# A change to a kernel

A Trainium2 kernel in Tile. Each change is traced through the code before it is run; then its result is given, and at the end why.

## The inputs

From the reference program:

~~~python
D_MODEL = 2048
BATCH = 1
SEQ = 256
DEPTH = 2
CHUNK = 128
EPS = 1e-6
D_FF = 4 * D_MODEL
N_RET_LAYERS = (DEPTH + 1) // 2
N_MLSTM_LAYERS = DEPTH // 2
RET_HEADS = D_MODEL // 256
RET_DK = D_MODEL // RET_HEADS
RET_QK = RET_HEADS * RET_DK
RET_V = 2 * D_MODEL
RET_DV = RET_V // RET_HEADS
RET_IN = 2 * RET_QK + 2 * RET_V
ROPE_BASE = 10000.0
ML_HEADS = 8
ML_QK = D_MODEL // 2
ML_DQK = ML_QK // ML_HEADS
ML_V = D_MODEL
ML_DV = ML_V // ML_HEADS
ML_IN = 2 * ML_QK + 2 * ML_V + 2 * ML_HEADS
GATE_SOFTCAP = 15.0
kernel_name = "hybrid_retention_mlstm_sqrelu_sandwich"
_drawn_inputs = setup_inputs
def setup_inputs(seed: int = 0) -> dict:
    key = jax.random.key(seed)
    ks = jax.random.split(key, 12)
    f32 = jnp.float32
    x = jax.random.normal(ks[0], (BATCH, SEQ, D_MODEL), f32)
    positions = jnp.broadcast_to(jnp.arange(SEQ, dtype=jnp.int32), (BATCH, SEQ))
    norm_g = 1.0 + 0.05 * jax.random.normal(ks[1], (DEPTH, 4, D_MODEL), f32)
    ret_w_in = jax.random.normal(ks[2], (N_RET_LAYERS, D_MODEL, RET_IN), f32) * D_MODEL ** -0.5
    ret_w_out = jax.random.normal(ks[3], (N_RET_LAYERS, RET_V, D_MODEL), f32) * RET_V ** -0.5
    mlstm_w_in = jax.random.normal(ks[4], (N_MLSTM_LAYERS, D_MODEL, ML_IN), f32) * D_MODEL ** -0.5
    i_bias = 0.1 * jax.random.normal(ks[5], (N_MLSTM_LAYERS, ML_HEADS), f32)
    f_bias = jnp.linspace(3.0, 6.0, ML_HEADS, dtype=f32)[None, :] \
        + 0.1 * jax.random.normal(ks[6], (N_MLSTM_LAYERS, ML_HEADS), f32)
    mlstm_b_gate = jnp.concatenate([i_bias, f_bias], axis=-1)
    mlstm_norm_g = 1.0 + 0.05 * jax.random.normal(ks[7], (N_MLSTM_LAYERS, ML_V), f32)
    mlstm_w_out = jax.random.normal(ks[8], (N_MLSTM_LAYERS, ML_V, D_MODEL), f32) * ML_V ** -0.5
    mlp_w1 = jax.random.normal(ks[9], (DEPTH, D_MODEL, D_FF), f32) * D_MODEL ** -0.5
    mlp_w2 = jax.random.normal(ks[10], (DEPTH, D_FF, D_MODEL), f32) * D_FF ** -0.5
    return {"x": x, "positions": positions, "norm_g": norm_g,
            "ret_w_in": ret_w_in, "ret_w_out": ret_w_out,
            "mlstm_w_in": mlstm_w_in, "mlstm_b_gate": mlstm_b_gate,
            "mlstm_norm_g": mlstm_norm_g, "mlstm_w_out": mlstm_w_out,
            "mlp_w1": mlp_w1, "mlp_w2": mlp_w2}
def setup_inputs(seed=0):
    import zlib
    import numpy as np
    out = dict(_drawn_inputs(seed))
    spreads = {}
    factors = {}
    for name, (base, spread) in spreads.items():
        noise = np.random.default_rng([zlib.crc32(name.encode()), seed]).standard_normal(out[name].shape)
        drawn = base * np.exp(spread * noise) if base else spread * noise
        out[name] = jnp.asarray(drawn.astype(out[name].dtype))
    for name, factor in factors.items():
        out[name] = (out[name] * factor).astype(out[name].dtype)
    return out
~~~

## The kernel

This version passes the check below. Parts that the changes do not touch are left out, as marked.

~~~python
from contextlib import ExitStack
import numpy as np
import concourse.bass as bass
import concourse.tile as tile
from concourse import mybir
from concourse.masks import make_identity
from concourse._compat import with_exitstack
F32 = mybir.dt.float32
F32R = mybir.dt.float32r
BF16 = mybir.dt.bfloat16
I32 = mybir.dt.int32
AF = mybir.ActivationFunctionType
# ... lines 13 to 15 left out
P = 128
D = 2048
KT = D // P
S = 256
EPS = 1e-6
MAGIC = 12582912.0
TWO_PI = float(np.float32(2.0 * np.pi))
HALF = float(np.float32(0.49999997))
KA = 2
KB = 2 * KA
UN = 4 // KA
CE = KA * 512
# ... lines 28 to 33 stand in the diff
    parts, rest = [], 0.15915494309189533576888376337251436
    for _ in range(n):
        m, e = np.frexp(rest)
        p = np.ldexp(np.floor(m * 4096.0), int(e) - 12)
        parts.append(float(np.float32(p)))
# ... lines 39 to 46 stand in the diff
    work = ctx.enter_context(tc.tile_pool(name="work", bufs=1))
    small = ctx.enter_context(tc.tile_pool(name="small", bufs=3))
    dram = ctx.enter_context(tc.tile_pool(name="dram", bufs=1, space=bass.MemoryType.DRAM))
    psA = ctx.enter_context(tc.tile_pool(name="psA", bufs=4, space=PSUM))
    psB = ctx.enter_context(tc.tile_pool(name="psB", bufs=4, space=PSUM))
    ident = const.tile([P, P], F32, name="ident")
    make_identity(nc, ident)
    neg_half = const.tile([P, 4], F32, name="neg_half")
    nc.gpsimd.memset(neg_half, -0.5)
    x_sb = const.tile([P, 2, D], F32, name="x_sb")
    yacc = const.tile([P, 2, D], F32, name="yacc")
    hT = const.tile([P, KT, 2 * S], F32R, name="hT")
# ... lines 59 to 70 stand in the diff
        loads.append(load)
        if easy:
            easy_ids.add(len(loads) - 1)
        return len(loads) - 1
    def step(fn, *ids):
        steps.append((ids, fn))
    now = [0]
# ... lines 78 to 93 stand in the diff
        for i in range(KA):
            xh = xt[:, kt0 + i, t * P:(t + 1) * P]
            xl = xt[:, kt0 + i, S + t * P:S + (t + 1) * P]
            nc.tensor.matmul(ps, xh, wh[:, i], start=first and i == 0, stop=False)
            nc.tensor.matmul(ps, xh, wl[:, i], start=False, stop=False)
            nc.tensor.matmul(ps, xl, wh[:, i], start=False, stop=last and i == KA - 1)
    def mm_b(ps, xt, kt0, w, first, last):
        wh = w[0].rearrange("p (t c) -> p t c", c=256)
        wl = w[1].rearrange("p (t c) -> p t c", c=256)
        for i in range(KB):
            xh = xt[:, kt0 + i, 0:S]
            xl = xt[:, kt0 + i, S:2 * S]
            for j in range(2):
                sl = slice(j * P, (j + 1) * P)
                o = ps[j][:, 0:S]
                nc.tensor.matmul(o, wh[:, i, sl], xh, start=first and i == 0, stop=False)
                nc.tensor.matmul(o, wh[:, i, sl], xl, start=False, stop=False)
# ... lines 111 to 119 stand in the diff
                box[t] = acc_tile()
            mm_a(box[t], hT, KA * c, t, ws[0], c == 0, c == n - 1)
        if skew:
            for t in range(2):
                for c in range(n):
                    def go(ws, t=t, c=c):
                        part(t, c, ws)
                        if c == n - 1:
                            evac(box[t], t)
                    step(go, ids[c])
        else:
            for c in range(n):
                if before is not None:
                    step(lambda ws, c=c: before(c))
                def go(ws, c=c):
                    for t in range(2):
                        part(t, c, ws)
                    if c == n - 1:
# ... lines 138 to 146 stand in the diff
                if not box:
                    box.extend([acc_tile(), acc_tile()])
                mm_b(box, hT, KB * c, ws[0], c == 0, c == n - 1)
                if c == n - 1:
                    evac([b[:, 0:S] for b in box])
# ... lines 152 to 162 stand in the diff
                        if c == 0:
                            box[t] = acc_tile()
                        mm_a(box[t], z, KA * c, t, ws[0], c == 0, c == UN - 1)
                    if c < UN - 1:
                        return
                    for t in range(2):
                        dst = yacc[:, t, nb * 512:(nb + 1) * 512]
                        if first:
                            nc.scalar.copy(dst, box[t])
                        else:
                            nc.vector.tensor_tensor(dst, box[t], dst, op=ALU.add)
# ... lines 174 to 181 stand in the diff
                for c in range(UN):
                    def go(ws, t=t, nb=nb, c=c):
                        z = zt()
                        if t == 0 and nb == 0 and c == 0:
                            load_rows(state, layer, which)
                        if nb == 0 and c == 0:
                            state["ss"] = small.tile([P, 4], F32, tag="ss", name="ss")
                        if c == 0:
                            state["ps"] = acc_tile()
                        ps = state["ps"]
                        mm_a(ps, z, KA * c, t, ws[0], c == 0, c == UN - 1)
                        if c < UN - 1:
                            return
                        y = yacc[:, t, nb * 512:(nb + 1) * 512]
                        nc.vector.tensor_tensor(y, ps, y, op=ALU.add)
                        g = state["rows"][nb // 2][:, (nb % 2) * 512:(nb % 2 + 1) * 512]
                        ss = state["ss"][:, nb:nb + 1]
                        if nb < 3:
                            later(1, lambda: (square_sum(y, ss),
                                              nc.gpsimd.tensor_tensor(y, y, g, op=ALU.mult)))
                        else:
                            square_sum(y, ss)
                            r = rstd_of(state["ss"], D)
                            nc.vector.tensor_tensor(y, y, g, op=ALU.mult)
                            residual(t, r, gcol, final)
                    step(go, ids[nb][c])
    def load_rows(state, layer, which):
        rows = []
        for i, tag in enumerate(("va", "vb")):
            r = work.tile([P, 1028], F32, tag=tag, name="rows")
            nc.gpsimd.dma_start(
                out=r[:, 0:1024],
                in_=grows[layer:layer + 1, which, i * 1024:(i + 1) * 1024].partition_broadcast(P))
            rows.append(r)
        state["rows"] = rows
    def square_sum(src, acc):
        junk = work.tile([P, 512], BF16, tag="rc", name="junk")
        nc.scalar.activation(junk[:, 0:src.shape[-1]], src, AF.Square, accum_out=acc)
    def rstd_many(ss, n, k):
        m = small.tile([P, k], F32, tag="mm", name="mm")
        nc.vector.tensor_scalar(m, ss, 1.0 / n, EPS, op0=ALU.mult, op1=ALU.add)
        r = small.tile([P, k], F32, tag="rm", name="rm")
        nc.gpsimd.tensor_tensor(r, m, neg_half[:, 0:k], op=ALU.pow)
        return r
    def rstd_of(ss, n, parts=4, out=None):
        v = small.tile([P, 1], F32, tag="v", name="v")
        if parts > 1:
            nc.vector.tensor_reduce(v, ss, axis=AX.X, op=ALU.add)
            ss = v
        m = small.tile([P, 1], F32, tag="m", name="m")
        nc.vector.tensor_scalar(m, ss, 1.0 / n, EPS, op0=ALU.mult, op1=ALU.add)
        if out is None:
            out = small.tile([P, 1], F32, tag="r", name="r")
        nc.gpsimd.tensor_tensor(out, m, neg_half[:, 0:1], op=ALU.pow)
        return out
# ... lines 237 to 248 stand in the diff
        later(delays[4], lambda: norm(t))
    def turn_x(t, nb, gcol):
        transpose_split(x_sb[:, t, nb * 512:(nb + 1) * 512], hT, 4 * nb, t, gcol)
    def norm(t):
        ss = small.tile([P, 4], F32, tag="ss2", name="ss2")
        for nb in range(4):
            later(nb, lambda nb=nb: square_sum(x_sb[:, t, nb * 512:(nb + 1) * 512], ss[:, nb:nb + 1]))
        def finish():
            rstd_of(ss, D, out=rs[:, t, 0:1])
            nc.gpsimd.tensor_scalar(rs[:, t, 1:2], rs[:, t, 0:1], 0.5, None, op0=ALU.mult)
        later(5, finish)
    def row_scale():
        ps = psB.tile([P, S], F32, tag="b", name="rr")
        for t in range(2):
            nc.tensor.matmul(ps[:, t * P:(t + 1) * P], rs[:, t, 0:1].broadcast_to([P, P]), ident,
                             start=True, stop=True)
        nc.scalar.copy(rrow, ps)
    def transpose_split(src, dst, kt0, t, gcol=None):
        ps = psB.tile([P, 4, P], F32, tag="b", name="tr")
        for i in range(4):
            nc.tensor.transpose(ps[:, i, :], src[:, i * P:(i + 1) * P], ident)
        hs = slice(t * P, (t + 1) * P)
        ls = slice(S + t * P, S + (t + 1) * P)
        if gcol is None:
            h = dst[:, kt0:kt0 + 4, hs]
            nc.scalar.copy(h, ps)
            nc.vector.tensor_tensor(dst[:, kt0:kt0 + 4, ls], ps, h.bitcast(F32), op=ALU.subtract)
        else:
            for i in range(4):
                nc.scalar.mul(dst[:, kt0 + i, hs], ps[:, i, :], gcol[:, kt0 + i:kt0 + i + 1])
            for i in range(4):
                h = dst[:, kt0 + i, hs]
                g = gcol[:, kt0 + i:kt0 + i + 1]
                nc.vector.scalar_tensor_tensor(dst[:, kt0 + i, ls], ps[:, i, :], g, h.bitcast(F32),
                                               op0=ALU.mult, op1=ALU.subtract)
    def z_tile():
        return work.tile([P, 4, 2 * S], F32R, tag="zT", name="zT", bufs=2)
    cos = const.tile([P, S], F32, name="cos")
    sin = const.tile([P, S], F32, name="sin")
    inv = small.tile([P, 1], F32, tag="inv", name="inv", bufs=1)
    nc.gpsimd.dma_start(out=inv, in_=inv_freq)
    pos_i = work.tile([P, S], I32, tag="z", name="pos_i", bufs=2)
    nc.gpsimd.dma_start(out=pos_i, in_=positions.partition_broadcast(P))
    def make_rotary():
        def tmp(nm):
            tag = {"ang": "s0", "al": "s2", "acc": "s3", "rnd": "rc", "frac": "rs"}[nm]
            return work.tile([P, S], F32, tag=tag, name=nm)
        ang = tmp("ang")
        nc.vector.tensor_copy(ang, pos_i)
        nc.vector.tensor_scalar(ang, ang, inv, None, op0=ALU.mult)
        ahr = work.tile([P, S], F32R, tag="s1", name="ahr")
        nc.vector.tensor_copy(ahr, ang)
        ah = ahr.bitcast(F32)
        al = tmp("al")
        nc.vector.tensor_tensor(al, ang, ah, op=ALU.subtract)
        p = inv_two_pi_parts(5)
        acc = tmp("acc")
        rnd = tmp("rnd")
        nc.vector.tensor_scalar(acc, ah, p[4], None, op0=ALU.mult)
        for src, c in ((al, p[3]), (ah, p[3]), (al, p[2])):
            nc.vector.scalar_tensor_tensor(acc, src, c, acc, op0=ALU.mult, op1=ALU.add)
        frac = tmp("frac")
        def fold(src, c):
            nc.vector.tensor_scalar(rnd, src, c, MAGIC, op0=ALU.mult, op1=ALU.add)
            nc.vector.tensor_scalar(rnd, rnd, MAGIC, None, op0=ALU.subtract)
            nc.vector.scalar_tensor_tensor(frac, src, c, rnd, op0=ALU.mult, op1=ALU.subtract)
            nc.vector.tensor_tensor(acc, acc, frac, op=ALU.add)
        def angle(dst, shift):
            if shift:
                nc.vector.tensor_scalar(acc, acc, shift, None, op0=ALU.add)
            nc.vector.tensor_scalar(rnd, acc, MAGIC, None, op0=ALU.add)
            nc.vector.tensor_scalar(rnd, rnd, MAGIC, None, op0=ALU.subtract)
            nc.vector.tensor_tensor(frac, acc, rnd, op=ALU.subtract)
            nc.vector.tensor_scalar(frac, frac, HALF, -HALF, op0=ALU.min, op1=ALU.max)
            nc.scalar.activation(dst, frac, AF.Sin, scale=TWO_PI)
        for n, (src, c) in enumerate(((ah, p[2]), (al, p[1]), (ah, p[1]), (al, p[0]), (ah, p[0]))):
            later(2 + n, lambda src=src, c=c: fold(src, c))
        later(8, lambda: angle(sin, 0.0))
        later(9, lambda: angle(cos, 0.25))
        later(10, scale_rotary)
    def scale_rotary():
        row_scale()
        nc.vector.tensor_tensor(cos, cos, rrow, op=ALU.mult)
        nc.vector.tensor_tensor(sin, sin, rrow, op=ALU.mult)
    def spread(scores, values, turn, last):
        def go():
            values()
            later(4, lambda: turn(0))
            later(5 if last else 6, lambda: turn(1))
        return {0: scores, 2: go} if last else [scores, go]
    def retention_phase(layer):
        live = [dict() for _ in range(RH)]
        def v_evac(h):
            def go(ps, t):
                if t == 0:
                    live[h]["v"] = work.tile([P, 1028], F32, tag="va", name="v")
                nc.scalar.mul(live[h]["v"][:, t * 512:(t + 1) * 512], ps, rs[:, t, 0:1])
            return go
        def g_evac(h):
            def go(ps, t):
                if t == 0:
                    live[h]["g"] = work.tile([P, 1028], F32, tag="vb", name="g")
                nc.scalar.activation(live[h]["g"][:, t * 512:(t + 1) * 512], ps, AF.Silu,
                                     scale=rs[:, t, 0:1])
            return go
        def qk_evac(h, nm, scale):
            def go(ps):
                a = work.tile([P, 2, S], F32, tag="rc", name="rc")
                b = work.tile([P, 2, S], F32, tag="rs", name="rs")
                for j in range(2):
                    for dst, f in ((a, cos), (b, sin)):
                        if scale == 1.0:
                            nc.vector.tensor_tensor(dst[:, j], ps[j], f, op=ALU.mult)
                        else:
                            nc.vector.scalar_tensor_tensor(dst[:, j], ps[j], scale, f,
                                                           op0=ALU.mult, op1=ALU.mult)
                r = work.tile([P, 2, S], F32, tag=nm, name=nm, bufs=2)
                nc.gpsimd.tensor_tensor(r[:, 0, :], a[:, 0, :], b[:, 1, :], op=ALU.subtract)
                nc.gpsimd.tensor_tensor(r[:, 1, :], a[:, 1, :], b[:, 0, :], op=ALU.add)
                live[h][nm] = r
                if nm == "q":
                    dc = work.tile([P, 384], F32, tag="w", name="dc", bufs=2)
                    nc.gpsimd.dma_start(out=dc, in_=decay[h])
                    live[h]["dc"] = dc
            return go
        def attn(h, last=False):
            L = live[h]
            def scores():
                ps = psB.tile([P, 384], F32, tag="b", name="sc")
                for m, n0, n1, c0 in ((0, 0, 256, 0), (1, 128, 256, 256)):
                    for d in range(2):
                        nc.tensor.matmul(ps[:, c0:c0 + n1 - n0], L["k"][:, d, m * P:(m + 1) * P],
                                         L["q"][:, d, n0:n1], start=d == 0, stop=d == 1)
                pt = work.tile([P, 384], F32, tag="pt", name="pt", bufs=2)
                nc.vector.tensor_tensor(pt, ps, L["dc"], op=ALU.mult)
                L["pt"] = pt
            def values():
# ... lines 386 to 399 left out
                def scale():
                    L["z"] = []
                    for t in range(2):
                        z = work.tile([P, 512], F32, tag="z", name="z", bufs=2)
                        nc.vector.tensor_scalar(z, pv[t], mv[:, t, 0:1], r[:, t:t + 1],
                                                op0=ALU.subtract, op1=ALU.mult)
                        nc.vector.tensor_tensor(z, z, L["g"][:, t * 512:(t + 1) * 512], op=ALU.mult)
                        L["z"].append(z)
                later(1, scale)
            def turn(t):
                if t == 0:
                    L["zT"] = z_tile()
# ... lines 412 to 430 stand in the diff
        for h in range(1, RH):
            in_qk(h, attn(h - 1))
# ... lines 433 to 464 stand in the diff
                    if c == 0:
                        box.append(acc_tile()[:, 0:S])
                    wh = ws[0][0].rearrange("p (t c) -> p t c", c=P)
                    wl = ws[0][1].rearrange("p (t c) -> p t c", c=P)
                    for i in range(KG):
                        xh, xl = hT[:, KG * c + i, 0:S], hT[:, KG * c + i, S:2 * S]
                        first, last = c + i == 0, c == n - 1 and i == KG - 1
                        nc.tensor.matmul(box[0], wh[:, i], xh, start=first, stop=False)
                        nc.tensor.matmul(box[0], wh[:, i], xl, start=False, stop=False)
                        nc.tensor.matmul(box[0], wl[:, i], xh, start=False, stop=last)
                    if c == n - 1:
                        gate_math(box[0])
                if c == n - 1:
                    step(lambda ws: row_scale())
                step(go, chunk(load(c)))
        def gate_math(ps):
            tags = {"e": "s0", "u": "s1", "d": "s2", "ln": "s3", "ig": "rc", "fg": "rs", "M": "s1",
                    "bc": "s2", "a": "s0", "mo": "s3", "ab": "rs"}
            def t8(nm):
                return work.tile([P, S], F32, tag=tags[nm], name=nm)[0:8]
            one8 = work.tile([P, P], F32, tag="z", name="one8", bufs=2)[0:8]
            nc.gpsimd.memset(one8, 1.0)
            b15 = small.tile([8, 2], F32, tag="b15", name="b15", bufs=1)
            nc.vector.tensor_scalar(b15, bg_sb, 1.0 / 15.0, None, op0=ALU.mult)
            ig, fg = t8("ig"), t8("fg")
            raw = work.tile([P, S], F32, tag="s0", name="graw")
            nc.vector.tensor_tensor(raw[0:40], ps[0:40], rrow[0:40], op=ALU.mult)
            nc.scalar.activation(ig, raw[0:8, :], AF.Tanh, bias=b15[:, 0:1], scale=1.0 / 15.0)
            nc.scalar.activation(fg, raw[32:40, :], AF.Tanh, bias=b15[:, 1:2], scale=1.0 / 15.0)
            nc.vector.tensor_scalar(ig, ig, 15.0, None, op0=ALU.mult)
            nc.vector.tensor_scalar(fg, fg, 15.0, None, op0=ALU.mult)
            e, u, d = t8("e"), t8("u"), t8("d")
            nc.vector.scalar_tensor_tensor(d, fg, -1.0, fg, op0=ALU.mult, op1=ALU.max)
# ... lines 498 to 508 left out
            for c in range(2):
                sl = slice(c * P, (c + 1) * P)
# ... lines 511 to 534 left out
        def v_evac(g):
            def go(ps, t):
                if t == 0:
                    v = work.tile([P, 1028], F32, tag="va", name="v")
                    live[g]["v"] = v.rearrange("p (t h c) -> p t h c", t=2, h=2)
                    nc.gpsimd.memset(live[g]["v"][:, :, :, 256:257], 1.0)
                nc.scalar.mul(live[g]["v"][:, t, :, 0:256], ps.rearrange("p (h c) -> p h c", h=2),
                              rs[:, t, 0:1])
            return go
        def o_evac(g):
            def go(ps, t):
                if t == 0:
                    live[g]["o"] = work.tile([P, 1028], F32, tag="vb", name="o")
                o = live[g]["o"][:, t * 512:(t + 1) * 512]
                nc.scalar.activation(o, ps, AF.Tanh, scale=rs[:, t, 1:2])
                nc.gpsimd.tensor_scalar(o, o, 0.5, 0.5, op0=ALU.mult, op1=ALU.add)
            return go
        def qk_evac(g, nm, scale):
            def go(ps):
                r = work.tile([P, 2, S], F32, tag=nm, name=nm, bufs=2)
                for j in range(2):
                    if scale is None:
                        nc.vector.tensor_tensor(r[:, j], ps[j], rrow, op=ALU.mult)
                    else:
                        nc.vector.scalar_tensor_tensor(r[:, j], ps[j], scale, rrow,
                                                       op0=ALU.mult, op1=ALU.mult)
                live[g][nm] = r
            return go
        def attn(g):
# ... lines 564 to 595 left out
            def values():
# ... lines 597 to 606 left out
                for i, ps in enumerate(pv):
                    t, h = i // 2, 2 * g + i % 2
                    di = d[:, i:i + 1]
                    nc.vector.tensor_scalar(di, ps[:, 256:257], -1.0, gt["en"][:, t, h:h + 1],
                                            op0=ALU.mult, op1=ALU.max)
# ... lines 612 to 614 left out
                for i, ps in enumerate(pv):
                    junk = work.tile([P, 512], BF16, tag="rc", name="junk")
                    nc.scalar.activation(junk[:, 0:256], ps[:, 0:256], AF.Square, scale=d[:, i:i + 1],
                                         accum_out=ss[:, i:i + 1])
                def scale():
                    r = rstd_many(ss, 256.0, 4)
                    nc.gpsimd.tensor_tensor(r, r, d, op=ALU.mult)
                    def finish():
                        L["z"] = []
                        for t in range(2):
                            z = work.tile([P, 512], F32, tag="z", name="z", bufs=2)
                            for j in range(2):
                                i = 2 * t + j
                                o = L["o"][:, t * 512 + j * 256:t * 512 + (j + 1) * 256]
                                nc.vector.scalar_tensor_tensor(z[:, j * 256:(j + 1) * 256],
                                                               pv[i][:, 0:256], r[:, i:i + 1], o,
                                                               op0=ALU.mult, op1=ALU.mult)
                            L["z"].append(z)
                    later(1, finish)
                later(1, scale)
            def turn(t):
                if t == 0:
                    L["zT"] = z_tile()
                transpose_split(L["z"][t], L["zT"], 0, t, mg_sb[:, 4 * g:4 * g + 4])
            def values_next():
                values()
                if g + 1 < G:
                    live[g + 1]["load_m"]()
# ... lines 643 to 654 stand in the diff
        in_o(0)
        step(lambda ws: gate_cols())
        in_qk(0)
        for g in range(1, G):
            in_qk(g, parts[g - 1])
# ... lines 660 to 672 stand in the diff
            r = work.tile([P, 512], F32, tag="z", name="r", bufs=2)
            nc.scalar.activation(r, ps, AF.Relu, scale=rs[:, t, 0:1])
            nc.vector.tensor_tensor(r, r, r, op=ALU.mult)
            first[t] = r
        def turn():
            mids[0] = z_tile()
            for t in range(2):
                transpose_split(first[t], mids[0], 0, t)
        def evac_cols(s, half):
            def go(ps):
                if half == 0:
                    mids[s] = z_tile()
                r = work.tile([P, 2, S], F32, tag="rc", name="r")
                for j in range(2):
                    nc.vector.scalar_tensor_tensor(r[:, j], ps[j], 0.0, rrow, op0=ALU.max, op1=ALU.mult)
                r2 = work.tile([P, 2, S], F32, tag="rs", name="r2")
                nc.gpsimd.tensor_tensor(r2, r, r, op=ALU.mult)
                h = mids[s][:, 2 * half:2 * half + 2, 0:S]
                nc.scalar.square(h, r)
                nc.vector.tensor_tensor(mids[s][:, 2 * half:2 * half + 2, S:2 * S], r2, h.bitcast(F32),
                                        op=ALU.subtract)
# ... lines 694 to 708 stand in the diff
    mlp_phase(1, True)
    last_use = {}
    for n, (ids, _) in enumerate(steps):
        for i in ids:
            last_use[i] = n
    tiles = {}
    gone = split = 0
# ... lines 716 to 723 stand in the diff
    ctx.enter_context(tc.manual_schedule())
    for n, (ids, fn) in enumerate(steps):
# ... lines 726 to 732 stand in the diff
            nc.scalar.copy(wh, raw)
            wl = wp.tile([P, CE], F32R, tag="wl", name="wl")
            tiles[split] = (wh, wl)
            def low(easy=split in easy_ids, wh=wh, wl=wl, raw=raw):
                h = wh.bitcast(F32)
                cut = CE // 2 if easy else CE
                if easy:
                    nc.gpsimd.tensor_tensor(wl[:, cut:CE], raw[:, cut:CE], h[:, cut:CE], op=ALU.subtract)
                nc.vector.tensor_tensor(wl[:, 0:cut], raw[:, 0:cut], h[:, 0:cut], op=ALU.subtract)
            if split in ids or n < 2:
                low()
            else:
                later(0, low)
            split += 1
        fn([tiles[i] for i in ids])
        for d in [d for d in due if d[0] <= n]:
            due.remove(d)
            d[1]()
def retention_decay():
    f = np.float32
    lg = np.log1p(-np.power(2.0, -5.0 - np.arange(RH))).astype(f)
    m = np.arange(P)[:, None]
    n = np.arange(S)[None, :]
    rel = (n - m)
# ... lines 757 to 762 stand in the diff
    f = np.float32
    c = np.ascontiguousarray
    a = {k: np.asarray(v) for k, v in inputs.items()}
# ... lines 766 to 782 stand in the diff
    nc = _bacc.Bacc("TRN2", target_bir_lowering=False, num_devices=1)
    args = [nc.dram_tensor(k, v.shape, mybir.dt.from_np(v.dtype), kind="ExternalInput").ap()
            for k, v in arrays.items()]
    out = nc.dram_tensor("out", (S, D), F32, kind="ExternalOutput").ap()
    with tile.TileContext(nc) as tc:
        trunk(tc, *args, out)
    r = _run(nc, [arrays], core_ids=[0])
    return r.results[0]["out"].reshape(1, S, D)
~~~

## The check

Each version is built for the chip and then run in the instruction-level simulator with its race detector on. The run must end, and the outputs must be finite and agree with the reference within bounds. A version can fail by a data race, a semaphore race, a deadlock, NaN or inf, wrong values, a read of memory that it has not written, or a refusal by the build. The simulator fills memory that was never written with NaN and refuses most reads of bytes that still belong to an earlier tile. Tile gives a tile its slot at its first write; tiles of one tag take their slots in the order in which the code first writes them, while other ready work may be reordered; a deadlock over slots is found when the kernel is built.

## Change 1, to the kernel above

~~~diff
--- before.py
+++ after.py
@@ -28,6 +28,9 @@
 KG = 4 * KA
 SPLIT = 9
 RAW = 4
+EASY = 4
+D0 = (3, 4, 6, 8, 9)
+D1 = (5, 6, 8, 10, 8)
 RH, RV, RG = 8, 4096, 8192
 MQ, MK, MV, MO, MG = 0, 1024, 2048, 4096, 6144
 def inv_two_pi_parts(n):
@@ -39,8 +42,8 @@
         rest -= p
     return parts
 @with_exitstack
-def trunk(ctx, tc, x, positions, gcols, grows, w_ri, w_ro, w_mi, b_gate, mg_cols, w_mo,
-          w1, w2, inv_freq, decay, out):
+def trunk(ctx, tc, x, xt, positions, gcols, grows, w_rqk, w_rvg, w_ro, w_mqk, w_mvo, w_mg, b_gate,
+          mg_cols, w_mo, w1a, w1b, w2, inv_freq, decay, out):
     nc = tc.nc
     const = ctx.enter_context(tc.tile_pool(name="const", bufs=1))
     wp = ctx.enter_context(tc.tile_pool(name="wp", bufs=SPLIT))
@@ -59,12 +62,17 @@
     gc_sb = const.tile([P, 2, 4, KT], F32, name="gc_sb")
     rs = const.tile([P, 2, 2], F32, name="rs")
     rrow = const.tile([P, S], F32, name="rrow")
-    def load_x(nb):
-        sl = slice(nb * 512, (nb + 1) * 512)
-        for t in range(2):
-            nc.sync.dma_start(out=x_sb[:, t, sl], in_=x[t * P:(t + 1) * P, sl])
-    load_x(0)
     nc.gpsimd.dma_start(out=gc_sb.rearrange("p a b k -> p (a b k)"), in_=gcols)
+    xt_sb = [work.tile([P, KT // 2, S], F32, tag="zT", name="xt_sb", bufs=2) for _ in range(2)]
+    def load_xt(k0, k1):
+        nc.sync.dma_start(out=xt_sb[k0 // 8][:, k0 % 8:(k1 - 1) % 8 + 1, :], in_=xt[:, k0:k1, :])
+    def load_x(t):
+        nc.sync.dma_start(out=x_sb[:, t, :], in_=x[t * P:(t + 1) * P, :])
+    load_xt(0, 2)
+    mg_sb = const.tile([P, KT], F32, name="mg_sb")
+    nc.gpsimd.dma_start(out=mg_sb, in_=mg_cols)
+    bg_sb = const.tile([8, 2], F32, name="bg_sb")
+    nc.gpsimd.dma_start(out=bg_sb, in_=b_gate)
     loads, steps = [], []
     easy_ids = set()
     def chunk(load, easy=False):
@@ -78,16 +86,8 @@
     due = []
     def later(delay, fn):
         due.append((now[0] + delay, fn))
-    def load_a(w, k0, c0):
-        def go(raw):
-            nc.sync.dma_start(out=raw.rearrange("p (t c) -> p t c", c=512),
-                              in_=w[k0:k0 + KA * P, c0:c0 + 512].rearrange("(t p) c -> p t c", p=P))
-        return go
-    def load_b(w, k0, c0):
-        def go(raw):
-            nc.sync.dma_start(out=raw.rearrange("p (t c) -> p t c", c=256),
-                              in_=w[k0:k0 + KB * P, c0:c0 + 256].rearrange("(t p) c -> p t c", p=P))
-        return go
+    def load_w(w):
+        return lambda raw: nc.sync.dma_start(out=raw, in_=w)
     def mm_a(ps, xt, kt0, t, w, first, last):
         wh = w[0].rearrange("p (t c) -> p t c", c=512)
         wl = w[1].rearrange("p (t c) -> p t c", c=512)
@@ -111,9 +111,9 @@
                 nc.tensor.matmul(o, wl[:, i, sl], xh, start=False, stop=last and i == KB - 1)
     def acc_tile():
         return psA.tile([P, 512], F32, tag="acc", name="acc")
-    def block_a(w, c0, evac, skew=False, easy=False, before=None):
+    def block_a(w, evac, skew=False, easy=False, before=None):
         n = KT // KA
-        ids = [chunk(load_a(w, KA * P * c, c0), easy) for c in range(n)]
+        ids = [chunk(load_w(w[c]), easy and c < EASY) for c in range(n)]
         box = {}
         def part(t, c, ws):
             if c == 0:
@@ -138,9 +138,9 @@
                         for t in range(2):
                             evac(box[t], t)
                 step(go, ids[c])
-    def block_b(w, c0, evac, between=()):
+    def block_b(w, evac, between=()):
         n = KT // KB
-        ids = [chunk(load_b(w, KB * P * c, c0)) for c in range(n)]
+        ids = [chunk(load_w(w[c])) for c in range(n)]
         box = []
         for c in range(n):
             def go(ws, c=c):
@@ -152,11 +152,11 @@
             step(go, ids[c])
             if (c + 1) % UN == 0 and c // UN < len(between):
                 step(lambda ws, f=between[c // UN]: f())
-    def out_slice(w, k0, zt, first, between={}):
+    def out_slice(w, zt, first, between={}):
         for nb in range(4):
             box = {}
             for c in range(UN):
-                i = chunk(load_a(w, k0 + KA * P * c, 512 * nb))
+                i = chunk(load_w(w[nb, c]))
                 def go(ws, nb=nb, c=c, box=box):
                     z = zt()
                     for t in range(2):
@@ -174,8 +174,8 @@
                 step(go, i)
                 if UN * nb + c in between:
                     step(lambda ws, f=between[UN * nb + c]: f())
-    def out_last(w, k0, zt, layer, which, gcol, final):
-        ids = [[chunk(load_a(w, k0 + KA * P * c, 512 * nb)) for c in range(UN)] for nb in range(4)]
+    def out_last(w, zt, layer, which, gcol, final):
+        ids = [[chunk(load_w(w[nb, c])) for c in range(UN)] for nb in range(4)]
         state = {}
         for t in range(2):
             for nb in range(4):
@@ -237,12 +237,16 @@
     def residual(t, r, gcol, final):
         for nb in range(4):
             sl = slice(nb * 512, (nb + 1) * 512)
-            nc.vector.scalar_tensor_tensor(x_sb[:, t, sl], yacc[:, t, sl], r, x_sb[:, t, sl],
-                                           op0=ALU.mult, op1=ALU.add)
+            if final and t and nb == 0:
+                nc.scalar.mul(yacc[:, t, sl], yacc[:, t, sl], r)
+                nc.gpsimd.tensor_tensor(x_sb[:, t, sl], yacc[:, t, sl], x_sb[:, t, sl], op=ALU.add)
+            else:
+                nc.vector.scalar_tensor_tensor(x_sb[:, t, sl], yacc[:, t, sl], r, x_sb[:, t, sl],
+                                               op0=ALU.mult, op1=ALU.add)
             if final:
-                nc.sync.dma_start(out=out[t * P:(t + 1) * P, sl], in_=x_sb[:, t, sl])
+                (nc.sync if nb % 2 else nc.scalar).dma_start(out=out[t * P:(t + 1) * P, sl], in_=x_sb[:, t, sl])
         if not final:
-            pre_norm(t, gcol, (4, 5, 6, 7, 8) if t else (3, 4, 5, 6, 9))
+            pre_norm(t, gcol, D1 if t else D0)
     def pre_norm(t, gcol, delays):
         for nb in range(4):
             later(delays[nb], lambda nb=nb: turn_x(t, nb, gcol))
@@ -412,19 +416,24 @@
                 transpose_split(L["z"][t], L["zT"], 0, t)
             return spread(scores, values, turn, last)
         def in_v(h):
-            block_a(w_ri, RV + 512 * h, v_evac(h))
+            block_a(w_rvg[h], v_evac(h))
         def in_g(h):
-            block_a(w_ri, RG + 512 * h, g_evac(h))
+            block_a(w_rvg[RH + h], g_evac(h))
         def in_qk(h, between=()):
-            block_b(w_ri, 256 * h, qk_evac(h, "q", 1.0), between[0:2])
-            block_b(w_ri, 2048 + 256 * h, qk_evac(h, "k", 0.0625), between[2:4])
+            block_b(w_rqk[h], qk_evac(h, "q", 1.0), between[0:2])
+            block_b(w_rqk[RH + h], qk_evac(h, "k", 0.0625), between[2:4])
         def start(c):
-            for nb in {0: (0, 1), 2: (2,), 4: (3,)}.get(c, ()):
-                for t in range(2):
-                    turn_x(t, nb, gc_sb[:, 0, 0, :])
-            if c in (2, 4):
-                norm(c // 2 - 1)
-        block_a(w_ri, RV, v_evac(0), before=start)
+            for kt in (2 * c, 2 * c + 1):
+                src = xt_sb[kt // 8][:, kt % 8, :]
+                g = gc_sb[:, layer, 0, kt:kt + 1]
+                nc.scalar.mul(hT[:, kt, 0:S], src, g)
+                nc.vector.scalar_tensor_tensor(hT[:, kt, S:2 * S], src, g, hT[:, kt, 0:S].bitcast(F32),
+                                               op0=ALU.mult, op1=ALU.subtract)
+            if c == 0:
+                later(15, lambda: norm(0))
+                later(17, lambda: norm(1))
+        ev = v_evac(0)
+        block_a(w_rvg[0], lambda ps, t: later(8, lambda: ev(ps, t)), before=start)
         step(lambda ws: make_rotary())
         in_g(0)
         in_qk(0)
@@ -433,32 +442,23 @@
             in_v(h)
             in_g(h)
             if h < RH - 1:
-                out_slice(w_ro, 512 * (h - 1), lambda h=h: live[h - 1]["zT"], h == 1)
-        out_slice(w_ro, 512 * (RH - 2), lambda: live[RH - 2]["zT"], False, attn(RH - 1, True))
-        out_last(w_ro, 512 * (RH - 1), lambda: live[RH - 1]["zT"], layer, 1,
+                out_slice(w_ro[h - 1], lambda h=h: live[h - 1]["zT"], h == 1)
+        out_slice(w_ro[RH - 2], lambda: live[RH - 2]["zT"], False, attn(RH - 1, True))
+        out_last(w_ro[RH - 1], lambda: live[RH - 1]["zT"], layer, 1,
                  gc_sb[:, layer, 2, :], False)
     def mlstm_phase(layer):
         G = 4
         live = [dict() for _ in range(G)]
         gt = {}
-        mg_sb = const.tile([P, KT], F32, name="mg_sb")
-        bg_sb = const.tile([8, 2], F32, name="bg_sb")
-        def consts(ws=None):
-            nc.gpsimd.dma_start(out=mg_sb, in_=mg_cols)
-            nc.gpsimd.dma_start(out=bg_sb, in_=b_gate)
-        step(consts)
         def gates():
             n = KT // KG
             box = []
             def load(c):
                 def go(raw):
-                    nc.gpsimd.memset(raw, 0.0)
+                    nc.vector.memset(raw, 0.0)
                     rv = raw.rearrange("p (t c) -> p t c", c=P)
                     for i in range(2):
-                        nc.sync.dma_start(
-                            out=rv[:, :, 32 * i:32 * i + 8],
-                            in_=w_mi[KG * P * c:KG * P * (c + 1), MG + 8 * i:MG + 8 * i + 8].rearrange(
-                                "(t p) c -> p t c", p=P))
+                        nc.sync.dma_start(out=rv[:, :, 32 * i:32 * i + 8], in_=w_mg[c, i])
                 return go
             for c in range(n):
                 def go(ws, c=c):
@@ -643,12 +643,12 @@
             L["load_m"] = load_m
             return spread(scores, values_next, turn, g == G - 1)
         def in_v(g, skew=False):
-            block_a(w_mi, MV + 512 * g, v_evac(g), skew, skew)
+            block_a(w_mvo[g], v_evac(g), skew, skew)
         def in_o(g):
-            block_a(w_mi, MO + 512 * g, o_evac(g))
+            block_a(w_mvo[4 + g], o_evac(g))
         def in_qk(g, between=()):
-            block_b(w_mi, MQ + 256 * g, qk_evac(g, "q", None), between[0:2])
-            block_b(w_mi, MK + 256 * g, qk_evac(g, "k", float(np.float32(128.0 ** -0.5))), between[2:4])
+            block_b(w_mqk[g], qk_evac(g, "q", None), between[0:2])
+            block_b(w_mqk[4 + g], qk_evac(g, "k", float(np.float32(128.0 ** -0.5))), between[2:4])
         parts = [attn(g) for g in range(G)]
         in_v(0, skew=True)
         gates()
@@ -660,13 +660,13 @@
             in_v(g)
             in_o(g)
             if g < G - 1:
-                out_slice(w_mo, 512 * (g - 1), lambda g=g: live[g - 1]["zT"], g == 1)
-        out_slice(w_mo, 512 * (G - 2), lambda: live[G - 2]["zT"], False, parts[G - 1])
-        out_last(w_mo, 512 * (G - 1), lambda: live[G - 1]["zT"], layer, 1,
+                out_slice(w_mo[g - 1], lambda g=g: live[g - 1]["zT"], g == 1)
+        out_slice(w_mo[G - 2], lambda: live[G - 2]["zT"], False, parts[G - 1])
+        out_last(w_mo[G - 1], lambda: live[G - 1]["zT"], layer, 1,
                  gc_sb[:, layer, 2, :], False)
     def mlp_phase(layer, final):
         NS = 16
-        a, b = w1[layer], w2[layer]
+        a, b = w1b[layer], w2[layer]
         mids = [None] * NS
         first = {}
         def evac_rows(ps, t):
@@ -694,15 +694,15 @@
             return go
         def in_slice(s, between=()):
             for half in range(2):
-                block_b(a, 512 * s + 256 * half, evac_cols(s, half), between[2 * half:2 * half + 2])
-        block_a(a, 0, evac_rows, skew=True, easy=True)
+                block_b(a[2 * (s - 1) + half], evac_cols(s, half), between[2 * half:2 * half + 2])
+        block_a(w1a[layer], evac_rows, skew=True, easy=True)
         in_slice(1, [row_scale, turn])
         for s in range(2, NS):
-            out_slice(b, 512 * (s - 2), lambda s=s: mids[s - 2], s == 2)
+            out_slice(b[s - 2], lambda s=s: mids[s - 2], s == 2)
             in_slice(s)
-        out_slice(b, 512 * (NS - 2), lambda: mids[NS - 2], False)
+        out_slice(b[NS - 2], lambda: mids[NS - 2], False)
         nxt = None if final else gc_sb[:, layer + 1, 0, :]
-        out_last(b, 512 * (NS - 1), lambda: mids[NS - 1], layer, 3, nxt, final)
+        out_last(b[NS - 1], lambda: mids[NS - 1], layer, 3, nxt, final)
     retention_phase(0)
     mlp_phase(0, False)
     mlstm_phase(1)
@@ -716,8 +716,11 @@
     loaded = [0]
     def load_to(end):
         for i in range(loaded[0], min(end, len(loads))):
-            if 1 <= i <= 3:
-                load_x(i)
+            before = {1: (2, 4), 2: (4, 8), 4: (8, 12), 6: (12, 16)}
+            if i in before:
+                load_xt(*before[i])
+            if i in (8, 10):
+                load_x(i // 2 - 4)
             tiles[i] = wp.tile([P, CE], F32, tag="raw", name="raw", bufs=RAW)
             loads[i](tiles[i])
             loaded[0] = i + 1
@@ -726,7 +729,7 @@
         now[0] = n
         while gone < len(loads) and last_use[gone] < n:
             gone += 1
-        while split < len(loads) and split < gone + SPLIT and (n or not split):
+        while split < len(loads) and split < min(gone + SPLIT, (n + 1) // 2 if n < 16 else len(loads)):
             load_to(split + RAW)
             raw = tiles[split]
             wh = wp.tile([P, CE], F32R, tag="wh", name="wh")
@@ -757,6 +760,18 @@
     full = np.exp((np.maximum(rel, 0).astype(f)[None] * lg[:, None, None]).astype(np.float64))
     full = np.where(rel >= 0, full, 0.0).astype(f)
     return np.ascontiguousarray(np.concatenate([full, full[:, :, 0:P]], axis=2))
+def columns_a(w):
+    k, n = w.shape
+    return np.ascontiguousarray(w.reshape(k // (KA * P), KA, P, n // 512, 512).transpose(3, 0, 2, 1, 4)).reshape(
+        n // 512, k // (KA * P), P, CE)
+def columns_b(w):
+    k, n = w.shape
+    return np.ascontiguousarray(w.reshape(k // (KB * P), KB, P, n // 256, 256).transpose(3, 0, 2, 1, 4)).reshape(
+        n // 256, k // (KB * P), P, CE)
+def rows_a(w):
+    k, n = w.shape
+    return np.ascontiguousarray(w.reshape(k // 512, UN, KA, P, n // 512, 512).transpose(0, 4, 1, 3, 2, 5)).reshape(
+        k // 512, n // 512, UN, P, CE)
 def kernel(**inputs):
     import concourse.bacc as _bacc
     from concourse.bass_utils import run_bass_kernel_spmd as _run
@@ -766,17 +781,22 @@
     steps01 = np.arange(P, dtype=f) * (f(1) / f(P - 1))
     arrays = {
         "x": c(a["x"].reshape(S, D)),
+        "xt": c(a["x"].reshape(S, KT, P).transpose(2, 1, 0)),
         "positions": c(a["positions"].reshape(S)),
         "gcols": c(a["norm_g"].reshape(2, 4, KT, P).transpose(3, 0, 1, 2).reshape(P, 2 * 4 * KT)),
         "grows": c(a["norm_g"]),
-        "w_ri": c(a["ret_w_in"][0]),
-        "w_ro": c(a["ret_w_out"][0]),
-        "w_mi": c(a["mlstm_w_in"][0]),
+        "w_rqk": columns_b(a["ret_w_in"][0][:, 0:RV]),
+        "w_rvg": columns_a(a["ret_w_in"][0][:, RV:]),
+        "w_ro": rows_a(a["ret_w_out"][0]),
+        "w_mqk": columns_b(a["mlstm_w_in"][0][:, 0:MV]),
+        "w_mvo": columns_a(a["mlstm_w_in"][0][:, MV:MG]),
+        "w_mg": c(a["mlstm_w_in"][0][:, MG:].reshape(KT // KG, KG, P, 2, 8).transpose(0, 3, 2, 1, 4)),
         "b_gate": c(a["mlstm_b_gate"].reshape(2, 8).T),
         "mg_cols": c(a["mlstm_norm_g"].reshape(KT, P).T),
-        "w_mo": c(a["mlstm_w_out"][0]),
-        "w1": c(a["mlp_w1"]),
-        "w2": c(a["mlp_w2"]),
+        "w_mo": rows_a(a["mlstm_w_out"][0]),
+        "w1a": np.stack([columns_a(w[:, 0:512])[0] for w in a["mlp_w1"]]),
+        "w1b": np.stack([columns_b(w[:, 512:]) for w in a["mlp_w1"]]),
+        "w2": np.stack([rows_a(w) for w in a["mlp_w2"]]),
         "inv_freq": (10000.0 ** (-steps01.astype(np.float64))).astype(f).reshape(P, 1),
         "decay": retention_decay(),
     }
~~~

### Trace

1. Hunks in order.
 - Constants EASY, D0 and D1, and the new argument list.
 - `load_x` now moves one row tile. `xt_sb` adds two 8 KiB tiles in tag `zT` (bufs=2). `mg_sb` and `bg_sb` move to the start.
 - `load_w` replaces `load_a`/`load_b`; all weight indices become packed indices.
 - `residual` gains a scalar/gpsimd branch and scalar-queue stores; delays become D0/D1.
 - `start(c)` builds hT from `xt_sb`; `norm(0)` and `norm(1)` go to `later(15)` and `later(17)`; the first v evacuation goes to `later(8)`.
 - The raw memset moves to vector, with `w_mg` loads.
 - `load_to` places the x loads; the split bound becomes `(n + 1) // 2` for n < 16. The host packs the arrays.

2. Does packing keep the weight order? `columns_a` gives [n/512][chunk][p][t,c], which is the order `"(t p) c -> p t c"` gave. RV=4096 starts `w_rvg`, so v is index h and g at 8192 is 8+h = `RH + h`. The k part at column 2048 is index 8 of `w_rqk`. MK=1024 is index 4, and MO minus MV is 2048, hence `4 + g`. For `w1b`, (512s + 256half - 512)/256 = 2(s-1)+half. `rows_a` indexes [k/512][nb][UN]. `w_mg[c, i]` is [128, 8, 8], matching `rv[:, :, 32 * i:32 * i + 8]`. Values match.

3. Is each `xt_sb` slice written before `start` reads it? Steps alternate: n=2c is `start(c)`, n=2c+1 is the matmul of chunk c. `load_xt(0, 2)` is issued first and serves n=0. At n=1, split 0 calls `load_to(4)`, giving kt 2-3 at i=1 and 4-7 at i=2. At n=3, i=4 brings kt 8-11; at n=7, i=6 brings 12-15. They are needed at n=2, 4, 8 and 12. The slice ends are (k1-1)%8+1, so 4:8 for (12,16). These reads close.

4. Is chunk c split by step 2c+1? The bound is c+1 there, so split reaches c, and `split in ids` makes `low()` immediate. At n=15 the bound is 8, so chunks 0-7 are done.

5. At n=16, gone is 8, so nine chunks, 8-16, split in one step, with `later(0, low)` because ids is empty. Raw has four slots: loading i=12 (at split 9) needs raw 8, whose `low` is emitted only after `make_rotary`. Can that stall for ever? Scalar reaches the copy of raw 12 and stops. Vector first runs the immediate rotary ops on `pos_i`, `ang`, `al` and `acc`, which need nothing from scalar, then `low(8)`, which needs only wh 8. Raw 8 then frees. On per-engine order this drains.

6. Where do the moved norms land? `norm(0)` is due at 15. Its squares are due 15, 16, 17 and 18, but the due list is taken before they are appended, so they run at n=16, 16, 17 and 18. `norm(1)` runs at n=17 and appends squares due 17, 18, 19 and 20, which run at n=18, 18, 19 and 20. Before the change both norms were done by about n=13, before `make_rotary` at n=16.

7. Which tags meet there? `square_sum` takes `junk` in tag `"rc"`; pool `work` has bufs=1. `make_rotary` has `"rnd": "rc"`. The `rnd` tile takes its slot at its first write, in the first fold (2+0, so n=18). The folds entered the due list at n=16, `norm(1)`'s squares only at n=17. At n=18 the code order is therefore: `norm(0)` square nb=3, fold 0 (first write of `rnd`), then `norm(1)` square nb=0 writing a new `junk`. That `junk` must wait for `rnd` to be released.

8. When is `rnd` released? `angle(cos, 0.25)` is due at 25 and still writes and reads it. The squares of n=18, 19 and 20 therefore wait for vector work of n=25.

9. Does that vector work need anything behind the blocked square? At n=24 `nc.scalar.activation(dst, frac, AF.Sin, scale=TWO_PI)` reads `frac`; at n=25 vector overwrites `frac`, so it needs that Sin finished. The Sin is on scalar, after the blocked square. The `nc.scalar.copy(wh, raw)` of steps 19 onward are also behind it, and vector's `low` for those chunks stands ahead of the later folds. The Trainium skill's PSUM page states that ScalarE and VectorE queues are strict FIFO, so once issued in this order neither can pass.

10. Could the order of issue differ? The code enters `tc.manual_schedule()`, whose printed use pairs with a hand-timed `later` list, which suggests that code order is kept. If ready work could be moved ahead, the Sin and the copies would overtake the square; then `ev` for t=1 would only be late, and no cycle would remain. The printed lines do not define it, so this stays a likelihood. With code order the cycle is square(1,0) -> `rnd` release -> n=25 `frac` write -> Sin -> square(1,0).

11. Remaining places.
 - psA: v holds two tiles until n=23, g two from n=17, q first needs one at n=25, so four suffice.
 - `ev` reads `rs` at n=23; the finishes run at n=20 and n=22, earlier in the code. `row_scale` at n=26 follows both.
 - D1: with the last residual at step N, t=1 slices of hT are written at N+5, N+6, N+8 and N+10; t=1 matmuls begin at N+9, and kt 12 is first read at N+15. `norm(1)` finishes at N+13, before the t=1 evacuation at N+16.
 - D0: the last t=0 slice lands at N, before N+1.
 - The final-branch gpsimd op has only SBUF operands, legal for that engine.
 - The later `z_tile` in tag `zT` comes well after `start(7)` at n=14.

12. Forecast: data and addresses hold up throughout. The one serious fault is the `"rc"` slot, held by `rnd` from n=18 to n=25 while `norm(1)`'s `junk` asks for it in front of the Sin on scalar. A slot deadlock at build is expected; a pass remains possible if the schedule lifts ready scalar work over the square.

Verdict before the run: it deadlocks (chance of passing: 36 in 100).

### Result

The version deadlocked.

~~~text
DeadlockException: Deadlock detected!
Tile junk_407 (needed by I-408, InstActivation from kernel.py::219) is waiting for a slot of tag 'rc' of pool 'work' (bufs=1); all of that tag's slots are held by rnd_348.
Tile raw_436 (needed by I-437, InstDMACopy from kernel.py::90) is waiting for a slot of tag 'raw' (without tag= or offset=, a tile's tag is its name) of pool 'wp' (bufs=4); all of that tag's slots are held by raw_330, raw_335, raw_384, raw_412.
Tile acc_568 (needed by I-570, InstMatmult from kernel.py::109) is waiting for a slot of tag 'acc' (without tag= or offset=, a tile's tag is its name) of pool 'psA' (bufs=4); all of that tag's slots are held by acc_122, acc_129, acc_367, acc_374.
If the tiles on a line above must be live at the same time, raise bufs= for their tag or give some of them another tag.
  line 807, in kernel: with tile.TileContext(nc) as tc:
~~~

## Trying a fix

Steps 7 to 9 found it: junk_407, the output of I-408, is the `norm(1)` square refused the single `"rc"` slot by rnd_348. raw_436 and acc_568 wait behind blocked ScalarE work. `rnd` needs a slot outside `"rc"`; `"pt"` has two, idle until `scores`.

~~~diff
--- before.py
+++ after.py
@@ -296,5 +296,5 @@
     def make_rotary():
         def tmp(nm):
-            tag = {"ang": "s0", "al": "s2", "acc": "s3", "rnd": "rc", "frac": "rs"}[nm]
+            tag = {"ang": "s0", "al": "s2", "acc": "s3", "rnd": "pt", "frac": "rs"}[nm]
             return work.tile([P, S], F32, tag=tag, name=nm)
         ang = tmp("ang")
~~~

The squares share `"rc"` only with each other, so ScalarE reaches the Sin and the copies. `rnd` needs 1 KiB per partition, within the 1.5 KiB of `pt`, so space does not grow. Its last use is at n=25, before the first scores after n=32. The burst of nine splits at n=16 drains by queue order. A second fault hidden behind the deadlock, or a left-out early user of `"pt"`, remains the risk. Chance of passing: 86 in 100.

The patched version was refused by the build.

~~~text
AssertionError: In a pool, same tags must have the same bufs, align_bytes and offset, but bufs 2 != 1 or align_bytes 32 != 32 or offset None != None for pt
  line 808, in kernel: trunk(tc, *args, out)
  line 750, in trunk: fn([tiles[i] for i in ids])
  line 154, in <lambda>: step(lambda ws, f=between[c // UN]: f())
  line 386, in scores: pt = work.tile([P, 384], F32, tag="pt", name="pt", bufs=2)
~~~

### A second try, on top of the first

The deadlock message is gone: the build now reaches `scores`, although a refusal there does not yet show the whole program free of slot cycles. The first try had the right cause but its patch fell short. It gave `rnd` the tag `"pt"`, yet `tmp` calls `work.tile` without `bufs=`, so the pool's `bufs=1` applied. `scores` then asks for the same tag with `bufs=2`, and the assertion compares 2 with 1; `align_bytes` and `offset` agree. Every use of one tag must name the same count. `tmp` therefore has to pass 2 for `rnd` and leave its other four tags, `s0`, `s2`, `s3` and `rs`, at the pool's 1, which the printed users of those tags take. The second slot was already part of `pt` before the change.

~~~diff
--- before.py
+++ after.py
@@ -297,4 +297,6 @@
         def tmp(nm):
             tag = {"ang": "s0", "al": "s2", "acc": "s3", "rnd": "pt", "frac": "rs"}[nm]
+            if tag == "pt":
+                return work.tile([P, S], F32, tag=tag, name=nm, bufs=2)
             return work.tile([P, S], F32, tag=tag, name=nm)
         ang = tmp("ang")
~~~

Both printed users of `pt` now declare two slots, so the assertion holds and the tag stays at its 384-column size. `rnd` leaves `"rc"` to the squares and ends at n=25, before any scores. What remains is a fault later in the build or in the simulator that neither run has reached; the recount of the raw, `acc` and norm orders finds none. Chance of passing: 87 in 100.

The patched version passed the check.

The build and the simulator run now end, which confirms that `rc` was the blocking slot and that `bufs=2` answers the assertion; the patched version was not run on a chip. The patch cures the fault and gives up nothing of the change. In the first forecast, "share `"rc"` only with each other" holds only around n=16 to 20: `a = work.tile([P, 2, S], F32, tag="rc", name="rc")` takes it from n=28. In the second try, "the build now reaches `scores`" is no progress over the first run: the deadlock was raised at `with tile.TileContext(nc) as tc:`, where the scheduling is done on exit, while the assertion came earlier, inside the call of `trunk`. That refusal therefore said nothing about the deadlock; only the last run does.

## Why change 1 failed

The deciding rule comes from the message and the code: a tag with one slot serves its next tile only after the last use of the tile before. That last use must not depend on the waiting instruction or on work queued behind it.

In the passing kernel `norm(c // 2 - 1)` ran at n=4 and n=8, so every square was emitted by n=11, before `rnd` existed.

On a chip. The build stops while the instructions are being ordered, so no program exists and nothing reaches a chip.

The trace in hindsight. Steps 7 to 9 decided the verdict, and they hold. The recount agrees: squares of `norm(1)` at n=18, 18, 19 and 20, folds from n=18, the cosine angle at n=25. Step 10 left open whether `tc.manual_schedule()` keeps code order; the `raw` line of the message shows that ready ScalarE work was not lifted over the square here, since the copies of n=19 and later, with the `low` calls of those chunks, would otherwise have freed a slot for raw_436. Steps 10 and 12 miss that the `nc.vector.tensor_reduce` in the finish of `norm(1)`, at n=22, waits for the same squares and stands ahead of the n=24 and n=25 angles on VectorE, so lifting ScalarE work alone would not have removed the cycle. Step 5's drain of `raw` at n=16 is borne out by the patched version, which passes with that burst unchanged. The trace named no second fault, and the patched version showed none; the refusal in between came from the first patch.

To carry over. When a change moves deferred work, list for each tag whose slots can all be held the first write and last use of every tile now alive in that window. Then check whether the last use that would free a slot depends, directly or through other engines, on the waiter itself or on an instruction queued behind it on the same engine.
